# A change to a kernel

A Trainium2 kernel in raw Bass. Each change is traced through the code before it is run; then its result is given, and at the end why.

## The inputs

From the reference program:

~~~python
D_MODEL = 1024
BATCH = 1
SEQ = 512
DEPTH = 2
DEC_BATCH = 8
DEC_SEQ = 1
PAST_LEN = 1024
PAGE_SIZE = 128
N_MIXERS = 2
N_CONV_LAYERS = (DEPTH + 1) // 2
N_ATTN_LAYERS = DEPTH // 2
SC_WIDTH = 3
GROUPS = ((128, 1), (512, 4), (2048, 16))
N_GROUPS = len(GROUPS)
H_SLOT = 8
HEAD_DIM = 64
ATTN_WIDTH = H_SLOT * HEAD_DIM
QKV_WIDTH = N_GROUPS * 3 * ATTN_WIDTH
N_BUCKETS = 32
MAX_DISTANCE = 2048
QB = 128
D_FF = 2816
FFN_CONV_WIDTH = 3
EPS = 1e-6
SCALE = HEAD_DIM ** -0.5
NEG = -1e30
kernel_name = 'hybrid_shortconv_dilated_swa_convffn_step'
_drawn_inputs = setup_inputs
def setup_inputs(seed: int = 0) -> dict:
    key = jax.random.key(seed)
    ks = jax.random.split(key, 24)
    def nrm(k, shape, scale):
        return scale * jax.random.normal(k, shape, jnp.float32)
    buf = [min(win, PAST_LEN) for win, _ in GROUPS]
    return {
        'x_prompt': nrm(ks[0], (BATCH, SEQ, D_MODEL), 1.0),
        'x_sample': nrm(ks[1], (DEC_BATCH, DEC_SEQ, D_MODEL), 1.0),
        'state_sc_conv': nrm(ks[2], (N_CONV_LAYERS, DEC_BATCH, SC_WIDTH - 1, D_MODEL), 1.0),
        'cache_kv_d1': nrm(ks[3], (N_ATTN_LAYERS, DEC_BATCH, buf[0], 2, H_SLOT, HEAD_DIM), 1.0),
        'cache_kv_d4': nrm(ks[4], (N_ATTN_LAYERS, DEC_BATCH, buf[1], 2, H_SLOT, HEAD_DIM), 1.0),
        'cache_kv_d16': nrm(ks[5], (N_ATTN_LAYERS, DEC_BATCH, buf[2], 2, H_SLOT, HEAD_DIM), 1.0),
        'state_ffn_conv': nrm(ks[6], (DEPTH, DEC_BATCH, FFN_CONV_WIDTH - 1, D_FF), 1.0),
        'norm_mix': 1.0 + nrm(ks[7], (DEPTH, D_MODEL), 0.02),
        'norm_ffn': 1.0 + nrm(ks[8], (DEPTH, D_MODEL), 0.02),
        'sc_w_in': nrm(ks[9], (N_CONV_LAYERS, D_MODEL, 3 * D_MODEL), D_MODEL ** -0.5),
        'sc_conv_w': nrm(ks[10], (N_CONV_LAYERS, SC_WIDTH, D_MODEL), SC_WIDTH ** -0.5),
        'sc_w_out': nrm(ks[11], (N_CONV_LAYERS, D_MODEL, D_MODEL), D_MODEL ** -0.5),
        'attn_w_qkv': nrm(ks[12], (N_ATTN_LAYERS, D_MODEL, QKV_WIDTH), D_MODEL ** -0.5),
        'attn_q_norm': 1.0 + nrm(ks[13], (N_ATTN_LAYERS, HEAD_DIM), 0.02),
        'attn_k_norm': 1.0 + nrm(ks[14], (N_ATTN_LAYERS, HEAD_DIM), 0.02),
        'attn_w_out': nrm(ks[15], (N_ATTN_LAYERS, ATTN_WIDTH, D_MODEL), ATTN_WIDTH ** -0.5),
        'rel_bias': nrm(ks[16], (N_BUCKETS, N_GROUPS * H_SLOT), 0.5),
        'ffn_w_gate': nrm(ks[17], (DEPTH, D_MODEL, D_FF), D_MODEL ** -0.5),
        'ffn_w_up': nrm(ks[18], (DEPTH, D_MODEL, D_FF), D_MODEL ** -0.5),
        'ffn_conv_w': nrm(ks[19], (DEPTH, FFN_CONV_WIDTH, D_FF), FFN_CONV_WIDTH ** -0.5),
        'ffn_conv_b': nrm(ks[20], (DEPTH, D_FF), 0.02),
        'ffn_w_down': nrm(ks[21], (DEPTH, D_FF, D_MODEL), D_FF ** -0.5),
    }
def setup_inputs(seed=0):
    import zlib
    import numpy as np
    out = dict(_drawn_inputs(seed))
    spreads = {}
    factors = {'attn_q_norm': 8.0, 'attn_k_norm': 4.128, 'ffn_conv_b': 5.049}
    for name, (base, spread) in spreads.items():
        noise = np.random.default_rng([zlib.crc32(name.encode()), seed]).standard_normal(out[name].shape)
        drawn = base * np.exp(spread * noise) if base else spread * noise
        out[name] = __import__('jax').numpy.asarray(drawn.astype(out[name].dtype))
    for name, factor in factors.items():
        out[name] = (out[name] * factor).astype(out[name].dtype)
    return out
~~~

## The kernel

This version passes the check below. Parts that the changes do not touch are left out, as marked.

~~~python
import math
from contextlib import ExitStack
import numpy as np
import concourse.bass as bass
from concourse import mybir
F32 = mybir.dt.float32
F32R = mybir.dt.float32r
ALU = mybir.AluOpType
ACT = mybir.ActivationFunctionType
AX_X = mybir.AxisListType.X
P = 128
D = 1024
DK = D // P
SEQ = 512
NS = 8
HALF = 260
# ... lines 17 to 41 left out
QB = P // NCLS
ALL_CUT = HALF // 2
# ... lines 44 to 105 left out
def build(nc, x_prompt, x_sample, state_sc, cache1, cache4, cache16, state_ffn, norm_mix, norm_ffn, sc_w_in,
# ... lines 107 to 115 left out
    with ExitStack() as ctx:
        def sb(name, shape, dt=F32):
            return ctx.enter_context(nc.sbuf_tensor(name, shape, dt))
        def sem(name):
            return ctx.enter_context(nc.semaphore(name))
# ... lines 121 to 126 left out
        ssq = sb("ssq", [P, 2, HALF])
# ... lines 128 to 132 left out
        with ExitStack() as same:
            rms_ones_r = same.enter_context(nc.sbuf_tensor("rms_ones_r", [P, P], F32R))[:]
        rms_ones = sb("rms_ones", [P, P])
# ... lines 136 to 186 left out
        acc = ctx.enter_context(nc.psum_tensor("acc", [P, 2, 2, 512], F32))
        M = ctx.enter_context(nc.psum_tensor("M", [P, 2, 512], F32))
        N = ctx.enter_context(nc.psum_tensor("N", [P, 2, 512], F32))
# ... lines 190 to 221 left out
        ssq_ready = sem("ssq_ready")
# ... lines 223 to 296 left out
        fin_x = sem("fin_x")
# ... lines 298 to 330 left out
        B0, B1 = acc[:, 1, 0], acc[:, 1, 1]
# ... lines 332 to 349 left out
        def x_bank(m):
            return (M[:, 0], M[:, 1], N[:, 0], N[:, 1])[m % 4].rearrange("p (h n) -> p h n", h=2)
# ... lines 352 to 355 left out
        def square_at(m):
            if m in (4, 5):
                return (u, cv)[m - 4][:, 2:2 + 2 * HALF].rearrange("p (h n) -> p h n", h=2)
            return (ssq[:], sq, t1[:], y32[:], None, None, sq, t1[:])[m]
        def sample_rows(s, h2):
            return B0[s, 2 * P + h2:4 * P:QB + 2].rearrange("p (h n) -> p h n", h=2)
        def wo_bank(m):
            return (M, N, acc[:, 1], M, N, M, N, M)[m]
# ... lines 364 to 366 left out
        def _(sp):
# ... lines 368 to 409 left out
            def ffn(layer, gu, dn):
# ... lines 411 to 443 left out
                def down(it, c):
                    load(dn, it, c, wd, *DN_CUT[c % 3], it * (4 * P) + (c // 3) * P)
                if layer == 0:
                    with sp.Fori(0, 2) as it:
                        for c in range(12):
                            down(it, c)
                else:
                    for c in range(24):
                        down(c // 12, c % 12)
# ... lines 453 to 457 left out
            def weights(cc):
# ... lines 459 to 461 left out
                elif cc < 9 * NP_ + DK:
# ... lines 463 to 505 left out
            def sample_loads(ps, c):
# ... lines 507 to 514 left out
                elif c == 1:
# ... lines 516 to 518 left out
                elif c == 2:
# ... lines 520 to 525 left out
                elif c == 4:
# ... lines 527 to 533 left out
                elif c == 6:
# ... lines 535 to 613 left out
        def _(pool):
            pool.memset(rms_ones[:], 1.0 / D).then_inc(pool_set, 1)
# ... lines 616 to 630 left out
            def copy(b, g, first, rows, desc):
                lo = first * row
                pool.dma_start(
                    flat_out[g][bass.ds(b, 1), lo:lo + rows * row].rearrange("o (a c) -> (o a) c", a=desc),
                    flat_in[g][bass.ds(b, 1), lo + row:lo + row + rows * row]
# ... lines 636 to 657 left out
        def paired(a, b, cut):
            lo, hi = ((0, cut), (cut, HALF))[b]
            return a[:, :, lo:hi].rearrange("p h n -> p n h")
        def pair_bank(bank, b, cut):
            n = (cut, HALF - cut)[b]
            return bank[:, b, 0:2 * n].rearrange("p (n h) -> p n h", h=2)
# ... lines 664 to 697 left out
        def qkv_bank(cc):
            return M[:] if cc == 7 else acc[:, 1] if cc in (1, 3, 5, 8) else acc[:, 0]
# ... lines 700 to 702 left out
        @block.scalar
        def _(act):
            ch = Chain(act, act_chain)
            act.dma_start(xs_in, x_sample.rearrange("b s (k p) -> (b s k) p", p=P)).then_inc(xs_arrived, 16)
            act.dma_start(mix_rows, norm_mix.rearrange("l (k p) -> (l k) p", p=P)).then_inc(mix_rows_in, 16)
            act.dma_start(rows[0:2 * DK, 0, :], norm_ffn.rearrange("l (k p) -> (l k) p", p=P)) \
                .then_inc(gain_rows_in, 16)
            act.dma_start(rows[2 * DK:5 * DK, 0, :], sc_conv_w.rearrange("l j (k p) -> (l j k) p", p=P)) \
                .then_inc(gain_rows_in, 16)
            def split_hi(st, it, c):
                k = split_tiles(st, it, c)
                act.wait_ge(chunk_loaded[c % 4], st.loads(it, c))
                nc.scalar.activation(wh[c % 2][:, 0:k], wraw[:, c % 4, 0:k], ACT.Copy).then_inc(hi_done, 1)
            def step(st, it, c, last=False):
                g = st.chunk(it, c)
                if last and c >= st.per_body - 2:
                    return
                act.wait_ge(chunk_used, g + 1)
                for di, cc in ahead(st, c):
                    split_hi(st, it + di, cc)
            def keep_low(st, it, c, bank, dst):
                act.wait_ge(chunk_used, st.chunk(it, c) + 1)
                nc.scalar.activation(wide_set(dst), wide_part(bank, 1), ACT.Copy).then_inc(low_kept, 1)
            def gained(norm, m, n):
                act.wait_ge(x_ready, n + 1)
                c = GAIN[norm]
                if norm != 3:
                    act.wait_ge(ssq_ready, n + 1)
                nc.scalar.activation(hh[:, bass.ds(m, 1)], x[:, bass.ds(m, 1)], ACT.Copy,
                                     scale=params[:, bass.ds(m + c, 1)]).then_inc(h_ready, 1)
                if norm == 3:
                    act.wait_ge(ssq_ready, n + 1)
# ... lines 735 to 741 stand in the diff
                    early()
                act.wait_ge(ms_ready, 2 * norm + 1)
                src, dst = (by_half(N), cut2(r[:])) if norm else (N[:, :, 0:HALF], r[:])
                nc.scalar.activation(dst, src, ACT.Ln, bias=small[:, 7:8]).then_inc(ms_ready, 1)
                act.wait_ge(ms_ready, 2 * norm + 2)
                nc.scalar.activation(r[:], r[:], ACT.Exp, scale=-0.5).then_inc(r_ready, 1)
            def conv_act(v, f, hist, keep, nk, wcol, bcol):
                act.wait_ge(conv_done, v + 1)
                act.wait_ge(rows_kept, v + 1)
                ch.after(nc.scalar.activation(u_rows[:, :, 0:2],
                                              hist[:, :, bass.ds(f, 1)].rearrange("p (b w) o -> p b (w o)", w=2),
                                              ACT.Copy))
                act.wait_ge(u_ready, v + 1)
                if bcol is None:
                    nc.scalar.activation(cv[:], u[:, 0:CO], ACT.Copy,
                                         scale=params[:, bass.ds(f + wcol, 1)]).then_inc(c0_ready, 1)
                else:
                    nc.scalar.activation(cv[:], u[:, 0:CO], ACT.Identity, bias=params[:, bass.ds(f + bcol, 1)],
                                         scale=params[:, bass.ds(f + wcol, 1)]).then_inc(c0_ready, 1)
                k = newh[:, 0:18 * nk].rearrange("p (x f) -> p x f", f=nk)[:, :, bass.ds(f, 1)]
                nc.scalar.activation(k[:, 0:16].rearrange("p (b w) o -> p b (w o)", w=2), u_rows[:, :, 1:3], ACT.Copy)
                nc.scalar.activation(k[:, 16:18].rearrange("p w o -> p (w o)"), u[:, SEQ:SEQ + 2],
                                     ACT.Copy).then_inc(rows_kept, 1)
            def y_hi(n, slot):
                act.wait_ge(y_ready, n + 1)
                nc.scalar.activation(yh_r[:, bass.ds(slot, 1)].rearrange("p o h n -> p (o h) n"), y32[:],
                                     ACT.Copy).then_inc(yh_ready, 1)
            nc.scalar.preload_act_table_set("natural_log_exp_and_others")
            def x_high(m):
                act.wait_ge(xt_ready, m + 1)
                nc.scalar.activation(hh[:, m, :, 0:HP], x_bank(m), ACT.Copy,
                                     scale=params[:, PC_MIX + m:PC_MIX + m + 1]).then_inc(h_ready, 1)
# ... lines 774 to 796 left out
            for m in range(DK):
                if m >= 6:
                    act.wait_ge(ssq_ready, m - 4)
# ... lines 800 to 803 left out
            for v in range(DK):
                it, j = v // 4, v % 4
                for c, (dst, done) in enumerate(((t1[:], y_ready), (y32[:], yl_ready), (sq, u_ready))):
                    if v and 3 * v + c < 3 * DK - 1:
                        act.wait_ge(done, v)
                        keep_low(S_IN, it, 3 * j + c, acc[:, (3 * j + c) % 2], dst)
# ... lines 810 to 818 left out
            def ffn(layer, gu, dn, norm, v0, y0, x0, next_norm):
                pc = PC_L[layer]
                def gates(it, opened, first=False):
                    ch.begin(it, 2)
                    for i in range(2):
                        f = it * 2 + i
                        if not opened and (i or not first):
                            act.wait_ge(conv_done, f + (v0 + 1))
                            keep_low(gu, it, 2 * i, acc[:, 0], u_prompt)
# ... lines 828 to 835 left out
                        if not opened:
                            act.wait_ge(yl_ready, f + (v0 + YOFF[layer]))
                            keep_low(gu, it, 2 * i + 1, acc[:, 1], y32[:])
                            if i or not first:
                                step(gu, it, 2 * i + 1)
                        if opened and i == 1:
                            keep_low(gu, 1, 0, acc[:, 0], u_prompt)
# ... lines 843 to 858 left out
                def down(it, last, done=0):
# ... lines 860 to 865 left out
                if next_norm is None:
                    down(0, False)
                    down(1, True)
                else:
                    nc.scalar.preload_act_table_set("natural_log_exp_and_others")
                    down(0, False, 1)
                    down(1, False)
                    rms(next_norm, lambda: step(S_QKV, 0, 0))
            def rows_out(layer):
# ... lines 875 to 878 left out
                for j in range(4):
                    lo, hi = j * nt, (j + 1) * nt
                    if lo < ns:
                        n = min(hi, ns) - lo
                        act.dma_start(srows[lo:lo + n, :], newh_tok[0:n, j * P:(j + 1) * P]).then_inc(out_done, 16)
                    if hi > ns:
                        a = max(lo, ns)
                        act.dma_start(prows[a - ns:hi - ns, :], newh_tok[a - lo:nt, j * P:(j + 1) * P]) \
# ... lines 887 to 897 left out
            def first_gate():
                act.wait_ge(conv_done, DK + 1)
                keep_low(S_GU0, 0, 0, acc[:, 0], u_prompt)
# ... lines 901 to 919 left out
            def head_rms(q):
# ... lines 921 to 923 left out
                ch.after(nc.scalar.activation(cut2(inv), by_half(N), ACT.Ln, bias=small[:, 7:8]))
# ... lines 925 to 933 left out
            def keep_kv(p, g):
# ... lines 935 to 937 left out
                nc.scalar.activation(v_tok[:, p % 2, g], N[:, 1, :].rearrange("p (t d) -> p t d", t=4),
# ... lines 939 to 997 left out
            for j in range(NCLS):
# ... lines 999 to 1007 left out
                if j < NCLS - 1:
                    step(S_WO, 0, 2 * j)
                    pt_copies(n0 + j, N)
            sample_exp(p)
            pt_copies(n0 + 3, N)
# ... lines 1013 to 1024 left out
            def last_square(m):
                if m >= 6:
                    act.wait_ge(ssq_ready, 3 * DK + m - 4)
# ... lines 1028 to 1035 left out
            last_square(7)
            step(S_GU1, 0, 1)
            rms(3)
            ffn(1, S_GU1, S_DN1, 3, DK + FK, DK + FK, 4 * DK, None)
            act.wait_ge(fin_t, 1)
            nc.scalar.activation(tok_last[:, 1:4:2], M[:, 0, 0:2 * P].rearrange("p (t n) -> p t n", n=P),
                                 ACT.Copy).then_inc(fin_tok_act, 1)
            act.wait_ge(fin_t, 2)
            nc.scalar.activation(tok_last[:, 0], M[:, 1, 0:P], ACT.Copy).then_inc(fin_tok_act, 1)
            act.wait_ge(fin_tok_act, 2)
            act.dma_start(y_prompt[0, 0:P, (DK - 1) * P:D], tok_last[:, 0]).then_inc(out_done, 16)
        @block.vector
        def _(dve):
            V = nc.vector
            ch = Chain(dve, dve_chain)
            def split_lo(st, it, c):
                dve.wait_ge(hi_done, st.chunk(it, c) + 1)
                k = split_tiles(st, it, c)
                V.tensor_tensor(wl[c % 2][:, 0:k], wraw[:, c % 4, 0:k], wh[c % 2][:, 0:k].bitcast(F32),
                                ALU.subtract).then_inc(split_done, 1)
            def splits(st, it, c, last=False):
                if last and c >= st.per_body - 2:
                    return
                for di, cc in ahead(st, c):
                    split_lo(st, it + di, cc)
            def gained(norm, m, n, last=False):
                hm = hh[:, bass.ds(m, 1)].rearrange("p o h n -> p (o h) n").bitcast(F32)
                xm = x[:, bass.ds(m, 1)].rearrange("p o h n -> p (o h) n")
                dve.wait_ge(h_ready, n + 1)
                V.scalar_tensor_tensor(out=hl[:, bass.ds(m, 1)].rearrange("p o h n -> p (o h) n"), in0=xm,
                                       scalar=params[:, bass.ds(m + GAIN[norm], 1)], in1=hm,
                                       op0=ALU.mult, op1=ALU.subtract).then_inc(hl_ready, 1)
                dve.wait_ge(sq_ready, n + 1)
# ... lines 1069 to 1075 stand in the diff
                    early()
                dve.wait_ge(ms_ready, 2 * norm + 1)
                if norm < 2:
                    ch.after(V.memset(ssq[:], 0.0))
                dve.wait_ge(r_ready, norm + 1)
            def residual(st, it, c, par, m, n, wide):
                xm = x[:, bass.ds(m, 1)].rearrange("p o h n -> p (o h) n")
                dve.wait_ge(chunk_used, st.chunk(it, c) + 1)
                if wide is None:
                    V.tensor_tensor(cut2(xm), by_half(acc[:, par]), cut2(xm), ALU.add).then_inc(x_ready, 1)
                else:
                    V.tensor_tensor(wide_set(xm), wide_part(acc[:, par], 1), wide_set(xm), ALU.add).then_inc(x_sum, 1)
                    V.tensor_tensor(rest_set(xm), rest_part(acc[:, par]), rest_set(xm), ALU.add)
                    dve.wait_ge(x_sum, m + (wide + 1))
                    V.tensor_tensor(wide_set(xm), wide_part(acc[:, par], 0), wide_set(xm), ALU.add) \
                        .then_inc(x_ready, 1)
                dve.wait_ge(x_ready, n + 1)
                dve.sem_inc(acc_free, 1)
            def wide_readout(dst, src, factor, n):
                dve.wait_ge(low_kept, n)
                V.tensor_tensor(wide_set(dst), wide_part(src, 0), wide_set(dst), ALU.add).then_inc(set_sum, 1)
                V.tensor_tensor(rest_set(dst), rest_part(src), rest_set(factor), ALU.mult)
                dve.wait_ge(set_sum, n)
                return V.tensor_tensor(wide_set(dst), wide_set(dst), wide_set(factor), ALU.mult)
            def taps(v, f, w1, w2):
                dve.wait_ge(c0_ready, v + 1)
                ch.after(V.scalar_tensor_tensor(out=cv[:], in0=u[:, 1:1 + CO], scalar=params[:, bass.ds(f + w1, 1)],
                                                in1=cv[:], op0=ALU.mult, op1=ALU.add))
                V.scalar_tensor_tensor(out=cv[:], in0=u[:, 2:2 + CO], scalar=params[:, bass.ds(f + w2, 1)],
                                       in1=cv[:], op0=ALU.mult, op1=ALU.add).then_inc(conv_done, 1)
            def y_lo(n, slot):
                dve.wait_ge(yh_ready, n + 1)
                V.tensor_tensor(yl_r[:, bass.ds(slot, 1)].rearrange("p o h n -> p (o h) n"), y32[:],
# ... lines 1109 to 1115 left out
            V.memset(ssq[:], 0.0).then_inc(ssq_ready, 1)
            V.memset(small[:, 6:7], 0.0).then_inc(acc_free, 2)
            dve.wait_ge(setup_t, 1)
            V.tensor_copy(params[:, 0:2 * DK], acc[:, 1, 0, 0:2 * DK]).then_inc(params_ready, 1)
            dve.wait_ge(setup_t, 2)
            V.tensor_copy(x[:, :, :, HP:HALF],
                          N[:, 1, 64:64 + DK * NS].rearrange("p (h n m) -> p m h n", m=DK, h=2)).then_inc(rows_split, 1)
# ... lines 1123 to 1125 left out
            V.tensor_tensor(gained_rows.rearrange("p m h n -> p m (h n)"),
                            N[:, 1, 64:64 + DK * NS].rearrange("p (n m) -> p m n", m=DK),
# ... lines 1128 to 1160 left out
            def square_sum(norm, n, a, b, squares, sums=0):
                if squares:
                    dve.wait_ge(sq_ready, squares + norm * DK)
                if sums:
                    dve.wait_ge(ssq_ready, sums + (norm * DK + 1))
                last = V.tensor_tensor(square_at(b), square_at(a), square_at(b), ALU.add) if a \
                    else V.tensor_tensor(ssq[:], ssq[:], square_at(b), ALU.add)
                last.then_inc(ssq_ready, 2 if n == 6 else 1)
# ... lines 1169 to 1180 left out
            for v in range(DK):
                it, j = v // 4, v % 4
                for c, dst in enumerate((bb[:], cc_[:], xx)):
                    k = 3 * j + c
                    dve.wait_ge(chunk_used, S_IN.chunk(it, k) + 1)
                    src = M if v == 0 and c == 2 else acc[:, k % 2]
# ... lines 1187 to 1194 left out
                    if v == 0 and c == 1:
                        dve.wait_ge(setup_t, 3)
                        V.tensor_copy(params[:, 7 * DK:NPC], N[:, 0, 0:8 * FK])
                        V.tensor_copy(params[:, 2 * DK:7 * DK], N[:, 0, 8 * FK + P:8 * FK + P + 5 * DK])
                        V.tensor_copy(hist_sc[:].rearrange("p x f -> p (x f)"), N[:, 0, 8 * FK:8 * FK + P])
                        V.tensor_copy(hist_ffn[:, 0].rearrange("p x f -> p (x f)"), N[:, 1, 0:16 * FK]) \
# ... lines 1201 to 1215 left out
                if v == 0:
                    dve.wait_ge(setup_t, 4)
                    V.tensor_copy(hist_ffn[:, 1].rearrange("p x f -> p (x f)"), N[:, 1, 0:16 * FK]) \
# ... lines 1219 to 1221 left out
            V.tensor_copy(rms_ones_r, rms_ones[:])
# ... lines 1223 to 1225 left out
            def rows_flush(n):
                dve.wait_ge(rows_t, n + 1)
                if n == 0:
                    V.tensor_copy(newh_tok[:, 0:P], N[:, 1, 0:P])
                    V.tensor_copy(newh_tok[0:16, P:2 * P], N[0:16, 1, P:2 * P]).then_inc(rows_tok, 1)
                else:
                    dve.wait_ge(out_done, 16 * (2 if n == 1 else 7 + 2 * NG))
                    nt = 18 * FK // 4
                    V.tensor_copy(newh_tok[0:nt, :], N[0:nt, 1, :]).then_inc(rows_tok, 1)
            for m in range(DK):
                it, c = m // 4, m % 4
                residual(S_OUT, it, c, c % 2, m, m + DK, None if m < 2 else -2)
                splits(S_OUT, it, c)
                gained(1, m, m + DK)
                if m == 1:
                    rows_flush(0)
                    dve.wait_ge(vec_mm, 1)
                    for j in range(3):
                        last = V.tensor_copy(vec_sb_t[j], M[QB * j:QB * j + H, 0, :])
                    last.then_inc(vec_sb, 1)
            ch.begin()
            rms(1, lambda: splits(S_GU0, 0, 0))
            ch.end()
            def tile_blocks(m):
                for h2 in range(2):
                    last = V.transpose(xt_blocks[:, m, h2 * HP:(h2 + 1) * HP], x[:, m, h2, 0:HP])
                last.then_inc(tok_ready, 1)
                if m == DK - 2:
                    ch.after(V.memset(row_in, 0.0))
                    for h2 in range(2):
                        last = V.tensor_copy(row_in[:, :, h2 * HS:(h2 + 1) * HS], x[:, 0:DK - 1, h2, HP:HALF])
                    ch.after(last)
                    V.transpose(row_blocks.rearrange("p m n -> p (m n)"), row_in.rearrange("p m n -> p (m n)")) \
                        .then_inc(row_ready, 1)
            def last_residual_halves():
                for i, (b, lo, hi) in enumerate(((1, CUT, HALF), (0, 0, CUT))):
                    if i == 0:
                        dve.wait_ge(half_done, 1)
                    if i == 1:
                        dve.wait_ge(fin_t, 1)
                        V.tensor_copy(rows_last, N[0:HS, 1, 0:2 * P].rearrange("p (h n) -> p h n", h=2)) \
# ... lines 1267 to 1274 stand in the diff
                def gate_out(f, src):
                    dve.wait_ge(rows_kept, f + (v0 + 1))
                    V.tensor_tensor(cut2(u_prompt), prompt_by_half(src), cut2(prompt(r)), ALU.mult)
                    V.tensor_tensor(u_new, sample_by_half(src), sample(r), ALU.mult).then_inc(u_ready, 1)
                    dve.wait_ge(u_ready, f + (v0 + 1))
                    dve.sem_inc(acc_free, 1)
                def wide_gate_out(f, src):
                    n = 2 * f + (wide0 + 1)
                    dve.wait_ge(rows_kept, f + (v0 + 1))
                    dve.wait_ge(low_kept, n)
                    V.tensor_tensor(wide_set(u_prompt), wide_part(src, 0), wide_set(u_prompt), ALU.add) \
                        .then_inc(set_sum, 1)
                    V.tensor_tensor(rest_set(u_prompt), rest_part(src)[:, :, 0:CUT], rest_set(prompt(r)), ALU.mult)
                    V.tensor_tensor(u_new, sample_by_half(src), sample(r), ALU.mult)
                    dve.wait_ge(set_sum, n)
                    V.tensor_tensor(wide_set(u_prompt), wide_set(u_prompt), wide_set(r), ALU.mult).then_inc(u_ready, 1)
                    dve.wait_ge(u_ready, f + (v0 + 1))
                    dve.sem_inc(acc_free, 1)
                def gate_rows(f):
                    dve.wait_ge(silu_ready, f + (layer * FK + 1))
                    V.tensor_tensor(prompt(t1), conv_prompt(sv), prompt(r), ALU.mult)
                    ch.after(V.tensor_tensor(sample(t1), conv_rows(sv), sample(r), ALU.mult))
                def product_out(src, f=None):
                    if f is None:
                        ch.after(V.tensor_tensor(cut2(y32[:]), by_half(src), cut2(t1[:]), ALU.mult))
                    else:
                        ch.after(wide_readout(y32[:], src, t1[:], 2 * f + (wide0 + 2)))
                    dve.sem_inc(acc_free, 1)
                    dve.sem_inc(y_ready, 1)
                def opened_gates():
                    ch.begin(0, 6)
                    for i, (gate, up) in enumerate(((acc[:, 0], acc[:, 1]), (M, N))):
# ... lines 1307 to 1322 left out
                def gates(it, first=False):
                    ch.begin(it, 6)
                    for i in range(2):
# ... lines 1326 to 1330 left out
                        wide_gate_out(f, acc[:, 0])
# ... lines 1332 to 1340 left out
                        product_out(acc[:, 1], f)
# ... lines 1342 to 1351 left out
                def down(it, last):
# ... lines 1353 to 1367 left out
                if next_norm is None:
                    ch.begin()
                    down(0, False)
                    down(1, True)
                    ch.end()
                else:
                    with dve.Fori(0, 2) as it:
                        down(it, False)
# ... lines 1376 to 1383 left out
            def unit_max(n, h2):
# ... lines 1385 to 1388 left out
                V.tensor_tensor_reduce(out=lg[h2].rearrange("p (x n) -> p x n", x=2),
                                       in0=M[:, h2, :].rearrange("p (x n) -> p x n", x=2), in1=bias,
                                       scale=-1.0, scalar=BIG, op0=ALU.add, op1=ALU.min,
# ... lines 1392 to 1480 left out
            def key_sums(ps, g):
# ... lines 1482 to 1484 left out
                ch.after(V.tensor_reduce(out=sums, in_=k, axis=AX_X, op=ALU.add))
                sums = sums.rearrange("p (b h) -> p b h", h=2)
                bias = key_bias[0:SK[g], g:g + 1, 2 * ps:2 * ps + 2].to_broadcast([SK[g], NS, 2])
                V.tensor_tensor(sums, sums, bias, ALU.add).then_inc(samp_lt, 1)
            def sample_max(ps, bank):
                dve.wait_ge(samp_l, ps + 1)
                V.tensor_tensor_reduce(out=sl, in0=bank[0:W, 0:NSC], in1=small[0:W, 0:1].to_broadcast([W, NSC]),
                                       scale=-1.0, scalar=BIG, op0=ALU.add, op1=ALU.min,
# ... lines 1493 to 1502 left out
            def sample_y(ps):
                dve.wait_ge(ys_hi, ps + 1)
                for h2 in range(2):
                    s = slice(h2 * DH, h2 * DH + DH)
                    last = V.tensor_tensor(yl_r[s, ps, :, HP:HALF], sample_rows(s, h2), yh[s, ps, :, HP:HALF],
# ... lines 1508 to 1565 left out
            def part_residual(m):
                xm = x[:, m]
                dve.wait_ge(chunk_used, S_WO.chunk(0, m) + 1)
                V.tensor_tensor(cut2(xm), by_half(acc[:, 0]), cut2(xm), ALU.add).then_inc(acc_free, 1)
# ... lines 1570 to 1613 left out
            def last_residual(m):
# ... lines 1615 to 1617 left out
                V.tensor_tensor(cut2(x[:, m]), by_half(wo_bank(m)), cut2(x[:, m]), ALU.add).then_inc(x_ready, 1)
# ... lines 1619 to 1642 left out
            V.tensor_copy(tok_last[:, 2], N[:, 0, 0:P]).then_inc(fin_tok, 1)
        @block.tensor
        def _(pe):
            T = nc.tensor
            def transpose(out, in_):
                k = in_.shape[0]
                return T.transpose(out, in_, ident[0:k, 0:k])
            def products(st, it, c, par, nk, xh, xl, k0, first, last, inserts=None, cut=ALL_CUT,
                         dst=None):
                g = st.chunk(it, c)
                dst = acc[:, par] if dst is None else dst
                pe.wait_ge(split_done, g + 5)
                for k in range(nk):
                    if inserts and k in inserts:
                        inserts[k]()
                    for n, (w, a) in enumerate(((wh, xh), (wh, xl), (wl, xh))):
                        for b in range(2):
                            ins = T.matmul(pair_bank(dst, b, cut), w[c % 2][:, k, :],
                                           paired(a[:, k0 + k], b, cut),
                                           start=(first and k == 0 and n == 0),
                                           stop=(last and k == nk - 1 and n == 2))
                ins.then_inc(chunk_used, 1)
            def wide_products(st, it, c, par, nk, both, k0, first, last, inserts=None):
                g = st.chunk(it, c)
                pe.wait_ge(split_done, g + 5)
                h, l = wh[c % 2], wl[c % 2]
                wide, some, rest = wide_bank(acc[:, par]), pair_bank(acc[:, par], 0, CUT), \
                    pair_bank(acc[:, par], 1, CUT)
                for k in range(nk):
                    if inserts and k in inserts:
                        inserts[k]()
                    start, stop = first and k == 0, last and k == nk - 1
                    high, low = both[:, 0, k0 + k], both[:, 1, k0 + k]
                    T.matmul(wide, h[:, k, :], wide_pairs(both[:, :, k0 + k]), start=start, stop=False)
                    T.matmul(rest, h[:, k, :], paired(high, 1, CUT), start=start, stop=False)
                    T.matmul(rest, h[:, k, :], paired(low, 1, CUT), start=False, stop=False)
                    T.matmul(some, l[:, k, :], paired(high, 0, CUT), start=False, stop=stop)
                    ins = T.matmul(rest, l[:, k, :], paired(high, 1, CUT), start=False, stop=stop)
                ins.then_inc(chunk_used, 1)
# ... lines 1682 to 1688 stand in the diff
                    for i, part in enumerate((sq_high, sq_low)):
                        for b in range(2):
                            ins = T.matmul(pair_bank(N, b, ALL_CUT), rms_ones_r, paired(part, b, ALL_CUT),
                                           start=(i == 0), stop=(i == 1))
                else:
                    pe.wait_ge(ssq_ready, DK + 1)
                    for h2 in range(2):
                        ins = T.matmul(N[:, h2, 0:HALF], rms_ones[:], ssq[:, h2, :], start=True, stop=True)
                ins.then_inc(ms_ready, 1)
            def first_chunk(norm):
                def at(k):
                    pe.wait_ge(hl_ready, norm * DK + k + 1)
                return {k: (lambda k=k: at(k)) for k in range(DK)}
            def k_step(dst, c, k, xh, xl, first, last, cut=ALL_CUT, terms=(0, 1, 2)):
                for n in terms:
                    w, a = ((wh, xh), (wh, xl), (wl, xh))[n]
                    for b in range(2):
                        ins = T.matmul(pair_bank(dst, b, cut), w[c % 2][:, k, :], paired(a[:, k], b, cut),
                                       start=(first and n == 0), stop=(last and n == 2))
                return ins
            def warm(n):
                for _ in range(n):
                    T.matmul(acc[:, 1, 1, 0:P], rms_ones[:], rms_ones[:], start=True, stop=True)
            def x_transpose(m):
                if m < 2 or m % 2 == 0:
                    pe.wait_ge(x_in[m if m < 2 else m // 2 + 1], 16)
                if m == 3:
                    pe.wait_ge(rows_split, 4)
                if m >= 4:
                    pe.wait_ge(*x_copied(m - 4))
                for t in range(4):
                    ins = transpose(x_bank(m).rearrange("p h n -> p (h n)")[:, t * P:(t + 1) * P],
                                    xin[:, t, m * P:(m + 1) * P])
# ... lines 1722 to 1726 left out
            transpose(acc[:, 1, 0, 0:2 * DK], mix_rows).then_inc(setup_t, 1)
            pe.wait_ge(xs_arrived, 16)
            transpose(N[:, 1, 64:64 + DK * NS], xs_in).then_inc(setup_t, 1)
# ... lines 1730 to 1735 left out
            def open_chunk(m, terms, first=False, last=False):
                return k_step(acc[:, 0], 0, m, hh, hl, first, last, terms=terms)
# ... lines 1738 to 1759 left out
            for k in range(3):
                k_step(acc[:, 1], 1, k, hh, hl, k == 0, False, terms=(0, 1))
            pe.wait_ge(split_done, 6)
            for k in range(3):
                k_step(acc[:, 1], 1, k, hh, hl, False, False, terms=(2,))
            for k in range(3, DK):
                ins = k_step(acc[:, 1], 1, k, hh, hl, False, k == DK - 1)
# ... lines 1767 to 1770 left out
            for k in range(DK):
                if k == 5:
                    mean_square(0)
                if k == 7:
# ... lines 1775 to 1777 left out
                    transpose(N[:, 0, 8 * FK + P:8 * FK + P + 5 * DK], rows[0:5 * DK, 0, :])
                    for i in range(2):
                        transpose(N[:, 0, i * 4 * FK:(i + 1) * 4 * FK], rows[0:4 * FK, 1 + i, :])
                    transpose(N[:, 0, 8 * FK:8 * FK + P], rows[:, 3, :])
                    for j in range(3):
                        n = min(P, 16 * FK - j * P)
                        ins = transpose(N[:, 1, j * P:j * P + n], rows[0:n, 4 + j, :])
# ... lines 1785 to 1787 left out
            def state_rows():
                pe.wait_ge(params_ready, 2)
                for j in range(3):
                    n = min(P, 16 * FK - j * P)
                    ins = transpose(N[:, 1, j * P:j * P + n], rows[0:n, 7 + j, :])
# ... lines 1793 to 1803 left out
            for c, known in ((0, DK - 1), (1, DK - 3)):
                free_acc(S_OUT, 0, c)
                pe.wait_ge(split_done, S_OUT.chunk(0, c) + 5)
                for k in range(known):
                    k_step(acc[:, c], c, k, yh_r, yl_r, k == 0, False)
            pe.wait_ge(yl_ready, DK)
            k_step(acc[:, 0], 0, DK - 1, yh_r, yl_r, False, True).then_inc(chunk_used, 1)
            for k in range(DK - 3, DK):
                ins = k_step(acc[:, 1], 1, k, yh_r, yl_r, False, k == DK - 1)
# ... lines 1813 to 1815 left out
            transpose(N[:, 1, 0:P], newh[:, 0:P])
            transpose(N[0:16, 1, P:2 * P], newh[:, P:P + 16]).then_inc(rows_t, 1)
            pe.wait_ge(rb_in, 32)
            pe.wait_ge(gain_ready, 1)
            for g, j, lo, w in ((0, 0, 0, 512), (0, 1, 512, 512), (1, 2, V0, 256), (2, 2, V0 + 256, 256)):
                ins = T.matmul(M[QB * j:QB * j + H, 0, lo % 512:lo % 512 + w], rb[:, g * H:(g + 1) * H],
                               hotb[:, lo:lo + w], start=True, stop=True)
# ... lines 1823 to 1831 left out
            def ffn(layer, gu, dn, y0, norm):
                if norm is not None:
                    for c in range(4):
                        free_acc(gu, 0, c)
                        wide_products(gu, 0, c, c % 2, DK, h_both, 0, True, True,
                                      first_chunk(norm) if c == 0 else
                                      {1: lambda: mean_square(norm)} if c == 1 else None)
# ... lines 1839 to 1842 left out
                with pe.Fori(1 if norm is not None else 2, FK // 2) as it:
# ... lines 1844 to 1848 left out
                for j in range(4):
                    ins = transpose(N[0:nt, 1, j * P:(j + 1) * P], newh[:, j * nt:(j + 1) * nt])
                ins.then_inc(rows_t, 1)
                def down(it, c, narrow=False):
# ... lines 1853 to 1865 left out
                if norm is not None:
                    with pe.Fori(0, 2) as it:
                        for c in range(12):
                            down(it, c)
                    pe.wait_ge(rows_tok, layer + 2)
                else:
                    for c in range(12):
                        down(0, c)
                    for c in range(11):
                        down(1, c, c >= 9)
                    pe.wait_ge(rows_tok, layer + 2)
            ffn(0, S_GU0, S_DN0, DK, 1)
            def unit_logits(n):
# ... lines 1879 to 1887 left out
                for t in range(4):
                    q0, k0 = cls * P + QB * t, max(t - 1, 0) * P
                    for h2, s in enumerate(heads):
                        T.matmul(M[QB * t:QB * t + QB, h2, 0:2 * P], k[s, 0, q0:q0 + QB], k[s, 1, k0:k0 + 2 * P],
                                 start=True, stop=True)
                cq = slice(cls * P, (cls + 1) * P)
                for i in (1, 2):
                    for t in range(4):
                        q0 = cls * P + QB * t
                        for h2, s in enumerate(heads):
                            ins = T.matmul(M[QB * t:QB * t + QB, h2, (i + 1) * P:(i + 2) * P],
# ... lines 1899 to 1906 left out
            def unit_values(n):
# ... lines 1908 to 1913 left out
                for i in (1, 2):
                    for h2, s in enumerate(heads):
                        T.matmul(B1[s, OUT], v[:, i, cls, s], pt[h2][:, (i + 1) * P:(i + 2) * P],
                                 start=(i == 1), stop=False)
                for t in range(4):
                    for h2, s in enumerate(heads):
                        if t == 0:
                            lo, hi, e = 0, 2 * QB, pt[h2][:, P:P + 2 * QB]
                        elif t < 3:
                            lo, hi = QB * t, QB * (t + 2)
                            e = pt[h2][:, lo:lo + 2 * (P + QB)].rearrange("p (x n) -> p x n", x=2)[:, :, 0:QB]
                        else:
                            lo, hi, e = QB * t, P, pt[h2][:, QB * t:P]
                        ins = T.matmul(B1[s, OUT][:, lo:hi], v[:, 0, t, s], e, start=False, stop=(t == 3))
                ins.then_inc(o_ready, 1)
            def head_sums(q):
                for i, (s32, done) in enumerate(((sq_high, qsq_hi), (sq_low, qsq_lo))):
                    pe.wait_ge(done, q + 1)
                    for b in range(2):
                        ins = T.matmul(pair_bank(N, b, ALL_CUT), head_ones_r[:], paired(s32, b, ALL_CUT),
                                       start=(i == 0), stop=(i == 1))
                ins.then_inc(qms_ready, 1)
            def n_read(p, c):
                if c in (3, 4, 6, 7, 0, 1):
                    pe.wait_ge(inv_ready, 6 * p + (-1 if c == 0 else 0 if c == 1 else 2 * (c // 3) - 1 + c % 3))
                elif p or c > 2:
                    pe.wait_ge(kv_kept, 3 * p + c // 3)
            def kv_transpose(p, g):
                pe.wait_ge(acc_free, S_QKV.tile(0, 9 * p + 3 * g + 2) + 3)
                for t in range(4):
                    ins = transpose(N[:, 1, t * P:(t + 1) * P], v_t[:, t * P:(t + 1) * P])
# ... lines 1945 to 1963 left out
            def sample_values(ps):
# ... lines 1965 to 1971 left out
                for i in range(2):
                    for g in range(NG):
                        for t in range(4):
                            ins = T.matmul(B0[QB * t:QB * t + QB, i * P:i * P + P], pts[0:SK[g], g, :],
# ... lines 1976 to 1982 left out
            def sample_bias():
                pe.wait_ge(hots_in, 16 * 5)
                for g in range(2):
                    T.matmul(M[:, 0, g * H:g * H + H], hots[:, g * P:g * P + P], rb[0:NB, g * H:g * H + H],
                             start=True, stop=True)
                for g in range(NG):
                    o = 2 * P + g * SK[2]
                    ins = T.matmul(M[0:SK[2], 0, 2 * H:3 * H], hots[:, o:o + SK[2]], rb[0:NB, g * H:g * H + H],
                                   start=(g == 0), stop=(g == NG - 1))
                ins.then_inc(bias_mm, 1)
            for cc in range(9 * NP_):
# ... lines 1994 to 2040 left out
                elif cc == 1:
                    inserts = {1: lambda: mean_square(2)}
                elif cc == 9 * NP_ - 1:
                    inserts = {2: lambda: unit_values((NP_ - 1) * NCLS - 1), 4: last_sums,
                               5: lambda: sample_transpose(NP_ - 2)}
                elif p and c == 8:
# ... lines 2047 to 2066 left out
            for j in range(NCLS - 1):
                unit_transpose(n0 + j, N)
# ... lines 2069 to 2075 left out
            unit_transpose(n0 + 3, N)
# ... lines 2077 to 2082 left out
            def half_output(m, b):
                for i, (w, a) in enumerate(((wo_h, yh_r), (wo_h, yl_r), (wo_l, yh_r))):
                    ins = T.matmul(pair_bank(wo_bank(m), b, ALL_CUT), w[:, m, :], paired(a[:, NP_ - 1], b, ALL_CUT),
                                   start=(i == 0), stop=(i == 2))
                return ins
            def last_output(m):
                if m >= 3:
                    pe.wait_ge(x_ready, WO_FREED[m] + (3 * DK + 1))
                for i, (w, a) in enumerate(((wo_h, yh_r), (wo_h, yl_r), (wo_l, yh_r))):
                    for b in range(2):
                        ins = T.matmul(pair_bank(wo_bank(m), b, ALL_CUT), w[:, m, :], paired(a[:, NP_ - 1], b, ALL_CUT),
                                       start=(i == 0), stop=(i == 2))
                ins.then_inc(wo_used, 1)
            def gate_step(k):
# ... lines 2097 to 2100 left out
                ins = k_step(acc[:, 0], 0, k, hh, hl, k == 0, k == DK - 1, CUT)
                if k == DK - 1:
                    ins.then_inc(chunk_used, 1)
            def up_high(k):
                k_step(acc[:, 1], 1, k, hh, hl, k == 0, False, terms=(0, 1))
            def up_step(k, terms=(0, 1, 2)):
                ins = k_step(acc[:, 1], 1, k, hh, hl, k == 0, k == DK - 1, terms=terms)
# ... lines 2108 to 2125 left out
            gate_step(4)
            up_high(1)
            pe.wait_ge(split_done, S_GU1.chunk(0, 1) + 5)
            for k in range(2):
                up_step(k, (2,))
            up_step(2)
            gate_step(5)
            up_step(3)
            gate_step(6)
            gate_step(7)
            for k in range(4, DK):
                up_step(k)
            pe.wait_ge(x_ready, 4 * DK)
            pe.wait_ge(split_done, S_GU1.chunk(0, 2) + 5)
            for k in range(DK):
                if k == 5:
                    mean_square(3)
                ins = k_step(M, 0, k, hh, hl, k == 0, k == DK - 1, CUT)
            ins.then_inc(chunk_used, 1)
            pe.wait_ge(ms_ready, 2 * 3 + 2)
            pe.wait_ge(split_done, S_GU1.chunk(0, 3) + 5)
            for k in range(DK):
                ins = k_step(N, 1, k, hh, hl, k == 0, k == DK - 1)
            ins.then_inc(chunk_used, 1)
            ffn(1, S_GU1, S_DN1, DK + FK + NP_, None)
            def odd_transposes():
                pe.wait_ge(fin_x, 1)
                for h2 in range(2):
                    transpose(N[0:HS, 1, h2 * P:(h2 + 1) * P], x[:, DK - 1, h2, HP:HALF])
                for h2 in range(2):
                    ins = transpose(M[:, 0, h2 * P:(h2 + 1) * P], x[:, DK - 1, h2, P:2 * P])
                ins.then_inc(fin_t, 1)
# ... lines 2158 to 2163 stand in the diff
            for b in (1, 0):
                for k in range(k1 - k0):
                    if b == 0 and k == 5:
                        odd_transposes()
                    for n, (w, a) in enumerate(((wh, yh_r), (wh, yl_r), (wl, yh_r))):
                        ins = T.matmul(pair_bank(acc[:, 1], b, CUT), w[1][:, k, :],
                                       paired(a[:, k0 + k], b, CUT),
                                       start=False, stop=(k == k1 - k0 - 1 and n == 2))
                ins.then_inc(half_done, 1)
            even_transposes()
_INS = ['x_prompt', 'x_sample', 'state_sc_conv', 'cache_kv_d1', 'cache_kv_d4', 'cache_kv_d16', 'state_ffn_conv',
        'norm_mix', 'norm_ffn', 'sc_w_in', 'sc_conv_w', 'sc_w_out', 'attn_w_qkv', 'attn_q_norm', 'attn_k_norm',
        'attn_w_out', 'rel_bias', 'ffn_w_gate', 'ffn_w_up', 'ffn_conv_w', 'ffn_conv_b', 'ffn_w_down']
_OUTS = [(1, SEQ, D), (NS, 1, D), (1, 1, 2, D)] + [(1, 1, min(w, SEQ), 2, H, DH) for w, _ in GROUPS] + \
    [(2, 1, 2, FF), (1, NS, 2, D)] + [(1, NS, k, 2, H, DH) for k in KEEP] + [(2, NS, 2, FF)]
def kernel(**inputs):
    import numpy as _np
    import concourse.bacc as _bacc
    from concourse import mybir as _mybir
    from concourse.bass_utils import run_bass_kernel_spmd as _run
    nc = _bacc.Bacc("TRN2", target_bir_lowering=False, num_devices=1)
    given = [(name, inputs[name]) for name in _INS] + [("bias_onehot", bias_onehot()),
                                                       ("sample_onehot", sample_onehot())]
    arrays, args = {}, []
    for name, a in given:
        a = _np.ascontiguousarray(a)
        arrays[f"in_{name}_dram"] = a
        args.append(nc.dram_tensor(f"in_{name}_dram", a.shape, _mybir.dt.from_np(a.dtype), kind="ExternalInput").ap())
    for i, shape in enumerate(_OUTS):
        args.append(nc.dram_tensor(f"out_{i}_dram", shape, F32, kind="ExternalOutput").ap())
    build(nc, *args)
    got = _run(nc, [arrays], core_ids=[0]).results[0]
    return tuple(got[f"out_{i}_dram"] for i in range(len(_OUTS)))
~~~

## The check

Each version is built for the chip and then run in the instruction-level simulator with its race detector on. The run must end, and the outputs must be finite and agree with the reference within bounds. A version can fail by a data race, a semaphore race, a deadlock, NaN or inf, wrong values, a read of memory that it has not written, or a refusal by the build. The simulator fills memory that was never written with NaN and refuses most reads of bytes that still belong to an earlier tile.

## Change 1, to the kernel above

~~~diff
--- before.py
+++ after.py
@@ -735,7 +735,7 @@
                 nc.scalar.activation(sq, x[:, bass.ds(m, 1)].rearrange("p o h n -> p (o h) n"),
                                      ACT.Square).then_inc(sq_ready, 1)
             def rms(norm, early=None):
-                if norm:
+                if norm in (1, 2):
                     act.wait_ge(ssq_ready, (norm + 1) * DK + 1)
                     nc.scalar.activation(sq_high, ssq[:], ACT.Copy).then_inc(ssq_hi, 1)
                 if early:
@@ -1069,7 +1069,7 @@
                 dve.wait_ge(ssq_ready, n + 1)
                 V.tensor_tensor(ssq[:], ssq[:], sq, ALU.add).then_inc(ssq_ready, 1)
             def rms(norm, early=None):
-                if norm:
+                if norm in (1, 2):
                     dve.wait_ge(ssq_hi, norm)
                     V.tensor_tensor(sq_low, ssq[:], sq_high.bitcast(F32), ALU.subtract).then_inc(ssq_lo, 1)
                 if early:
@@ -1267,8 +1267,12 @@
                             .then_inc(fin_rows, 1)
                         dve.wait_ge(half_done, 2)
                     xm = x[:, DK - 1, :, lo:hi]
-                    V.tensor_tensor(xm, acc[:, 1, b, 0:2 * (hi - lo)].rearrange("p (n h) -> p h n", h=2), xm,
-                                    ALU.add).then_inc(fin_x, 1)
+                    down = acc[:, 1, b, 0:2 * (hi - lo)].rearrange("p (n h) -> p h n", h=2)
+                    if i == 0:
+                        V.tensor_tensor(xm, down, xm, ALU.add).then_inc(fin_x, 1)
+                    else:
+                        for h2 in range(2):
+                            V.tensor_tensor(xm[:, h2], down[:, h2], xm[:, h2], ALU.add).then_inc(fin_x, 1)
             def ffn(layer, gu, dn, v0, x0, next_norm, rows_n):
                 pc = PC_L[layer]
                 wide0 = WIDE[layer]
@@ -1682,7 +1686,12 @@
             def free_acc(st, it, t, d=2):
                 pe.wait_ge(acc_free, st.tile(it, t) + (3 - d))
             def mean_square(norm):
-                if norm:
+                if norm == 3:
+                    pe.wait_ge(ssq_ready, 4 * DK + 1)
+                    for b in range(2):
+                        ins = T.matmul(pair_bank(N, b, ALL_CUT), rms_ones[:], paired(ssq, b, ALL_CUT),
+                                       start=True, stop=True)
+                elif norm:
                     pe.wait_ge(ssq_lo, norm)
                     if norm == 1:
                         pe.wait_ge(ones_ready, 1)
@@ -2158,6 +2167,7 @@
             def even_transposes():
                 pe.wait_ge(fin_x, 2)
                 transpose(M[:, 1, 0:P], x[:, DK - 1, 0, 0:P]).then_inc(fin_t, 1)
+                pe.wait_ge(fin_x, 3)
                 transpose(N[:, 0, 0:P], x[:, DK - 1, 1, 0:P]).then_inc(fin_t, 1)
             k0, k1 = DN_CUT[2]
             pe.wait_ge(split_done, S_DN1.chunk(1, 11) + 5)
~~~

### Trace

1. The hunks, in order.
- Scalar `rms`: the `ssq_ready` wait and the copy `ssq` → `sq_high` (`ssq_hi` +1) are dropped for norm 3.
- Vector `rms`: the `ssq_hi` wait and the subtract into `sq_low` (`ssq_lo` +1) are dropped for norm 3.
- Vector `last_residual_halves`: for i = 1 (b = 0, columns 0:CUT) one add into `x[:, 7]` from `acc[:, 1, 0]` becomes two, one per h2, each `fin_x` +1.
- Tensor `mean_square(3)`: waits `ssq_ready >= 33`, then two matmuls with `rms_ones[:]` (F32) and `paired(ssq, b, ALL_CUT)` into `pair_bank(N, b, ALL_CUT)`, start and stop both true.
- Tensor `even_transposes`: `pe.wait_ge(fin_x, 3)` is added before the transpose of `x[:, 7, 1, 0:P]` into `N[:, 0, 0:P]`.

2. The count on `ssq_ready`. DK = 8. The opening `V.memset(ssq[:], 0.0).then_inc(ssq_ready, 1)` gives 1, and each norm adds 8, so norm n ends at 8(n+1)+1: 9, 17, 25, 33. Norm 0 on Tensor waits `DK + 1` = 9. The removed Scalar wait for norm 3 was `(norm + 1) * DK + 1` = 33. The new Tensor wait is `4 * DK + 1` = 33, the same value for the same read of `ssq`. In `square_sum` the increment is `2 if n == 6 else 1`; seven calls n = 0..6 give 6 + 2 = 8, so for norm 3 the values run 25 → 31 → 33 and 33 is landed on exactly by the last add. The calls are left out.

3. Does the final sum of norm 3 sit in `ssq`? `square_sum` writes `square_at(b)` when `a` is non-zero and `ssq[:]` when `a` is zero, with `square_at(0)` = `ssq[:]`. The removed line `activation(sq_high, ssq[:], ACT.Copy)` read the whole of `ssq[:]` after value 33 and fed the mean. The matmul now reads those bytes behind that value, from an increment attached to the Vector instruction that writes them. The read-after-write is closed by `pe.wait_ge(ssq_ready, 4 * DK + 1)`.

4. Shapes of the new matmuls. ALL_CUT = 130. For b = 0, `paired` takes `ssq[:, :, 0:130]` as "p n h": 128 × 130 × 2. For b = 1 it takes 130:260, again 130 × 2. `pair_bank` gives `N[:, b, 0:260]` as 130 × 2. That is 260 fp32 = 1040 bytes in a 2048-byte bank, under the limit of 512 columns that the Trainium skill, "PSUM — Partial Sum Buffer", sets for one matmul. Each b has its own bank, so `start=True` on b = 1 clears no bit of b = 0. The layout equals that of the old branch, so Scalar's `by_half(N)` for `norm` = 3 reads the right columns.

5. Operand legality. Both operands are F32 in SBUF, as in `T.matmul(N[:, h2, 0:HALF], rms_ones[:], ssq[:, h2, :], ...)`. New against that call is an F32 moving operand with three dims: partition, step 1 × 130, step 260 × 2. The partition stays in dim 0 and the largest offset is 259 + 260 = 519, inside the 520-element row. `paired` indexes `a[:, :, lo:hi]`, here on the tensor handle `ssq` of shape [P, 2, HALF], which takes three indices as in `ssq[:, h2, :]`. A builder restriction on a strided plain-fp32 moving operand remains an open risk: the Trainium skill does not say.

6. Who wrote `rms_ones`? `pool.memset(rms_ones[:], 1.0 / D)` at the start; Tensor has read it in `warm` and `mean_square(0)` long before, and Vector only reads it into `rms_ones_r`. No printed line rewrites it. The value is mean = Σ ssq / 1024 in fp32, at least as exact as the high and low split.

7. Waits lost on Tensor: `ssq_lo >= 3`, which implied Scalar had reached its copy in `rms(3)` and Vector its subtract. Could the write to N now overtake an earlier reader of N? N's last users before are `wo_bank(m)` for m = 1, 4, 6, read by Vector in `last_residual`, which raises `x_ready`. Tensor executes `pe.wait_ge(x_ready, 4 * DK)` = 32 ahead of the loop holding `mean_square(3)`, so all eight residual reads have completed. Scalar's `pt_copies(n0 + 3, N)` precedes its `last_square` calls, whose squares feed the sum behind `ssq_ready` = 33; the value products also consume those copies earlier. The overwrite of N is covered.

8. Waits lost on Scalar: `ssq_ready >= 33`. The next Scalar lines are `act.wait_ge(ms_ready, 7)` and the Ln into `r`. `ms_ready` reaches 7 from `ins.then_inc(ms_ready, 1)` on the b = 1 matmul, issued after Tensor's wait for 33, and matmuls finish in program order by the Trainium skill, "TensorE: Matmul & The Clock Gate". Scalar therefore still knows 33 before Ln, and both N banks are complete. `rms(3)` has no `early`.

9. Waits lost on Vector: `ssq_hi >= 3`. What follows is `early`, here `splits(S_GU1, 0, 1)`, then `dve.wait_ge(ms_ready, 7)`, no memset since norm ≥ 2, then `r_ready >= 4`. Any later write to `ssq`, or to storage shared with it, by Vector or Scalar stands behind `ms_ready >= 7`, which marks the end of the matmul read. `sq_high` and `sq_low` lose a write and their read together; `head_sums` uses `qsq_hi` and `qsq_lo` and lies earlier. `ssq_hi` and `ssq_lo` stop at 2, and the printed waits on them ask for at most 2.

10. Deadlock? The old Tensor wait depended on 33 through two hops at the same program point, k == 5; the new one depends on it directly, so no cycle is added.

11. `fin_x` by hand. i = 0: after `half_done >= 1`, the add on CUT:HALF, value 1. i = 1: after `fin_t >= 1` and `half_done >= 2`, h2 = 0 gives 2, h2 = 1 gives 3. All come from Vector, whose queue the PSUM page gives as strict FIFO. `odd_transposes` waits 1; the later increments need `fin_t >= 1`, which those transposes raise, so 1 is unambiguous. `even_transposes` waits 2 and reads `x[:, 7, 0, 0:P]`, written by the h2 = 0 add; it waits 3 and reads `x[:, 7, 1, 0:P]`, written by the h2 = 1 add. Another waiter on `fin_x` could only be in lines left out; none is printed.

12. Overlap newly allowed: the first transpose runs beside the h2 = 1 add. The transpose reads `x[:, 7, 0, 0:128]` and writes bank `M[:, 1]`; the add touches `x[:, 7, 1, 0:CUT]` and reads bank `acc[:, 1, 0]`. Bytes and banks are disjoint. The two adds write different halves of `x` and read alternate columns of one bank from one engine, each with a single PSUM input. Was `M[:, 1]` or `N[:, 0]` guarded by the end of the old add? Their earlier readers precede the h2 = 0 add or much earlier waits; Scalar's concurrent read is of `M[:, 0]`, and Vector's `rows_last` copy reads `N[0:HS, 1]`, other banks. `fin_t` still counts 1, 2, 3.

13. Weighing. No fault follows from the printed lines. The riskiest new access is Tensor's direct read of `ssq` with its write to N, closed by `pe.wait_ge(ssq_ready, 4 * DK + 1)` and `pe.wait_ge(x_ready, 4 * DK)`; next is the second transpose, closed by `pe.wait_ge(fin_x, 3)`. The residual doubt is a build refusal of the strided fp32 operand in step 5. The forecast is a pass.

Verdict before the run: it passes the check (chance of passing: 82 in 100).

### Result

The version read memory that it had not written, or went out of bounds.

~~~text
RuntimeError: Attempt to read data for sbuf tensor rms_ones (id: 19) accessed memory that's potentially conflicting with
  - rms_ones_r (line 134, 
~~~

## Trying a fix

The message, cut after "(line 134,", refuses a read of `rms_ones` (id 19) because its bytes conflict with `rms_ones_r`, the tensor allocated at line 134. That allocation sits in `with ExitStack() as same:`, which closes before `rms_ones` is allocated, so the two share bytes. Pool fills `rms_ones`; `mean_square(0)` reads it; then `V.tensor_copy(rms_ones_r, rms_ones[:])` rewrites the bytes under the other name. The change's `mean_square(3)` comes later and reads `rms_ones[:]` again. Step 6 missed that this copy rewrites the storage. The repair can read through the current owner, yet must do so as F32 beside the F32 `ssq`. `rms_ones_r.bitcast(F32)` does so without a further tile or copy. `warm` and `mean_square(0)` also name `rms_ones`, but are unchanged and passed before.

~~~diff
--- before.py
+++ after.py
@@ -1690,5 +1690,5 @@
                     pe.wait_ge(ssq_ready, 4 * DK + 1)
                     for b in range(2):
-                        ins = T.matmul(pair_bank(N, b, ALL_CUT), rms_ones[:], paired(ssq, b, ALL_CUT),
+                        ins = T.matmul(pair_bank(N, b, ALL_CUT), rms_ones_r.bitcast(F32), paired(ssq, b, ALL_CUT),
                                        start=True, stop=True)
                 elif norm:
~~~

The stationary operand now names the tensor that last wrote the bytes, and Tensor has waited for `ones_ready` since norm 1. The value 1/1024 is a power of two, so rounding to F32R leaves it unchanged. The same `bitcast(F32)` form already serves `wh` and `sq_high`. What remains is a possible refusal of the strided F32 moving operand, or an ordering fault that the first one hid. A pass is likely. Chance of passing: 85 in 100.

The patched version passed the check.

The run confirms the read through `rms_ones_r.bitcast(F32)` and shows that the strided F32 `paired(ssq, b, ALL_CUT)` builds; the patched version was not run on a chip. The patch only quiets the check: if both names start at one address, which is likely, TensorE reads the same bytes, holding 1/1024, as before. It adds no wait and gives up no part of the change.

## Why change 1 failed

The message names the two tensors, and the reads of `rms_ones` that pass before the copy show the rule: most reads are refused when their bytes were last written under the name of another, overlapping tensor. Before the change, `mean_square(0)` read `rms_ones[:]` ahead of the copy, and norms 1 to 3 named `rms_ones_r`. The new read is ordered by `pe.wait_ge(ssq_ready, 4 * DK + 1)`, which Vector raises after the copy.

The trace in hindsight. Step 6 went wrong: "Vector only reads it into `rms_ones_r`. No printed line rewrites it." It took two names for two buffers and did not look at their allocation, which is printed. The earlier reads that it cites prove nothing for a read placed after the copy.

Step 13's "No fault follows from the printed lines" falls with it, and so does its ranking of the risky accesses, which leaves out the read of `rms_ones`. The doubt from step 5, a build refusal of the strided fp32 operand, is answered: the patched version keeps `paired(ssq, b, ALL_CUT)` and passes. The counts that decide the order hold: `ssq_ready` 33 in step 2, `ms_ready` 7 in step 8, `fin_x` 1, 2, 3 in step 11. The split into seven `square_sum` calls in step 2 is inferred from lines left out.

To carry over. When a change in raw Bass reads an existing SBUF tensor at a later point than before, read its allocation. If another tensor shares its bytes, as one freed just ahead of it can, find the last write to those bytes before the new read and check which name made it.
